# Reworked start of the kernel: first modulation vectors computed on column tiles of the PE, norm kept in temporaries, PE order fixed by hand, background work rebalanced

A Trainium2 kernel in Tile, reviewed for correctness before it was run.

## The reference

~~~python
import jax
import jax.numpy as jnp
from jax import lax
import numpy as np
D_MODEL = 1024
BATCH = 1
SEQ = 256
DEPTH = 2
GRID_W = 64
CTX_LEN = 256
N_MIXERS = 3
MIX_CONV = 0
MIX_ATTN = 1
MIX_MLSTM = 2
NORM_EPS = 1e-6
FFN_HIDDEN = 2816
CONV_WIDTH = 3
ATTN_HEAD_DIM = 128
ATTN_Q_HEADS = D_MODEL // ATTN_HEAD_DIM
ATTN_KV_HEADS = 2
ATTN_GROUP = ATTN_Q_HEADS // ATTN_KV_HEADS
ATTN_Q_DIM = ATTN_Q_HEADS * ATTN_HEAD_DIM
ATTN_KV_DIM = ATTN_KV_HEADS * ATTN_HEAD_DIM
ATTN_QKV_DIM = ATTN_Q_DIM + 2 * ATTN_KV_DIM
Q_BLOCK = 128
ROPE_THETA = 10000.0
MLSTM_HEADS = 4
MLSTM_DV = D_MODEL // MLSTM_HEADS
MLSTM_DK = MLSTM_DV // 2
MLSTM_CHUNK = 64
MLSTM_KD = MLSTM_HEADS * MLSTM_DK
MLSTM_N_GATES = 4 * MLSTM_HEADS
MLSTM_KVG_DIM = MLSTM_KD + D_MODEL + MLSTM_N_GATES
MLSTM_IN_DIM = MLSTM_KVG_DIM + MLSTM_KD + D_MODEL
kernel_name = 'hybrid_conv_gqa_mlstm_dit'
def _ctx_read_at_or_after(i):
    return any((j % N_MIXERS) != MIX_CONV for j in range(i, DEPTH))
def _rms(t, g):
    t32 = t.astype(jnp.float32)
    y = t32 * lax.rsqrt(jnp.mean(t32 * t32, axis=-1, keepdims=True) + NORM_EPS)
    return y.astype(t.dtype) * g
def _modulate(t, g, shift, scale):
    return _rms(t, g) * (1 + scale) + shift
def _swiglu(h, w13, w2):
    gte, up = jnp.split(h @ w13, 2, axis=-1)
    return (jax.nn.silu(gte) * up) @ w2
def _dwconv3(t, k):
    rhs = k[:, None, :].astype(t.dtype)
    pad = CONV_WIDTH // 2
    return lax.conv_general_dilated(t, rhs, window_strides=(1,), padding=[(pad, pad)],
                                    dimension_numbers=('NWC', 'WIO', 'NWC'),
                                    feature_group_count=t.shape[-1])
def _short_conv_mixer(h, w_in, k, w_out):
    bgate, cgate, xv = jnp.split(h @ w_in, 3, axis=-1)
    return (bgate * _dwconv3(cgate * xv, k)) @ w_out
def _axial_rope_tables(n_tok, dtype):
    rows = n_tok // GRID_W
    row = jnp.repeat(jnp.arange(rows), GRID_W).astype(jnp.float32)
    col = jnp.tile(jnp.arange(GRID_W), rows).astype(jnp.float32)
    seg = ATTN_HEAD_DIM // 2
    inv = ROPE_THETA ** (-jnp.arange(seg // 2, dtype=jnp.float32) / (seg // 2))
    ang_r = row[:, None] * inv
    ang_c = col[:, None] * inv
    ang = jnp.concatenate([ang_r, ang_r, ang_c, ang_c], axis=-1)
    return jnp.cos(ang).astype(dtype), jnp.sin(ang).astype(dtype)
def _apply_rope(t, cos, sin):
    ts = t.reshape(t.shape[:-1] + (2, 2, ATTN_HEAD_DIM // 4))
    rot = jnp.stack([-ts[..., 1, :], ts[..., 0, :]], axis=-2).reshape(t.shape)
    return t * cos[:, None, :] + rot * sin[:, None, :]
def _attend(q, k, v):
    s = jnp.einsum('bqhgd,bkhd->bhgqk', q, k).astype(jnp.float32) * (ATTN_HEAD_DIM ** -0.5)
    p = jax.nn.softmax(s, axis=-1).astype(v.dtype)
    return jnp.einsum('bhgqk,bkhd->bqhgd', p, v)
def _gqa_mixer(h, hc, with_ctx_out, w_qkv, q_g, k_g, w_o, cos, sin):
    bsz, t = h.shape[:2]
    tc = hc.shape[1]
    w_q, w_kv = w_qkv[:, :ATTN_Q_DIM], w_qkv[:, ATTN_Q_DIM:]
    def proj_q(u):
        return _rms((u @ w_q).reshape(u.shape[0], u.shape[1], ATTN_Q_HEADS, ATTN_HEAD_DIM), q_g)
    def proj_kv(u):
        kv = u @ w_kv
        kk = _rms(kv[..., :ATTN_KV_DIM].reshape(u.shape[0], u.shape[1], ATTN_KV_HEADS, ATTN_HEAD_DIM), k_g)
        vv = kv[..., ATTN_KV_DIM:].reshape(u.shape[0], u.shape[1], ATTN_KV_HEADS, ATTN_HEAD_DIM)
        return kk, vv
    q = _apply_rope(proj_q(h), cos, sin)
    k, v = proj_kv(h)
    k = _apply_rope(k, cos, sin)
    kc, vc = proj_kv(hc)
    k_all = jnp.concatenate([kc, k], axis=1)
    v_all = jnp.concatenate([vc, v], axis=1)
    nblk = t // Q_BLOCK
    qb = q.reshape(bsz, nblk, Q_BLOCK, ATTN_KV_HEADS, ATTN_GROUP, ATTN_HEAD_DIM).swapaxes(0, 1)
    ob = lax.map(lambda qi: _attend(qi, k_all, v_all), qb)
    y = ob.swapaxes(0, 1).reshape(bsz, t, D_MODEL) @ w_o
    yc = None
    if with_ctx_out:
        qc = proj_q(hc).reshape(bsz, tc, ATTN_KV_HEADS, ATTN_GROUP, ATTN_HEAD_DIM)
        yc = _attend(qc, kc, vc).reshape(bsz, tc, D_MODEL) @ w_o
    return y, yc
def _mlstm_scan(q, k, v, ig, fg, state):
    with_out = q is not None
    bsz, t, nh = ig.shape
    L = MLSTM_CHUNK
    nc = t // L
    def chunks(a):
        return a.reshape((bsz, nc, L) + a.shape[2:]).swapaxes(0, 1)
    causal = jnp.tril(jnp.ones((L, L), dtype=bool))
    def step(carry, xs):
        C, n, m = carry
        if with_out:
            qc, kc, vc, ic, fc = xs
        else:
            kc, vc, ic, fc = xs
        A = jnp.cumsum(jax.nn.log_sigmoid(fc), axis=1)
        A_end = A[:, -1]
        w_end = A_end[:, None] - A + ic
        m_new = jnp.maximum(A_end + m, jnp.max(w_end, axis=1))
        e_end = jnp.exp(w_end - m_new[:, None])
        decay = jnp.exp(A_end + m - m_new)
        C_new = decay[..., None, None] * C + jnp.einsum('bsh,bshd,bshv->bhdv', e_end, kc, vc)
        n_new = decay[..., None] * n + jnp.einsum('bsh,bshd->bhd', e_end, kc)
        if not with_out:
            return (C_new, n_new, m_new), None
        Dm = A[:, :, None] - A[:, None] + ic[:, None]
        Dm = jnp.where(causal[None, :, :, None], Dm, -jnp.inf)
        inter = A + m[:, None]
        m_t = jnp.maximum(jnp.max(Dm, axis=2), inter)
        w = jnp.exp(Dm - m_t[:, :, None])
        s = jnp.einsum('bthd,bshd->btsh', qc, kc) * w
        sc = jnp.exp(inter - m_t)
        h_num = jnp.einsum('btsh,bshv->bthv', s, vc) + sc[..., None] * jnp.einsum('bthd,bhdv->bthv', qc, C)
        nq = jnp.sum(s, axis=2) + sc * jnp.einsum('bthd,bhd->bth', qc, n)
        hh = h_num / jnp.maximum(jnp.abs(nq), jnp.exp(-m_t))[..., None]
        return (C_new, n_new, m_new), hh
    xs = (chunks(k), chunks(v), chunks(ig), chunks(fg))
    if with_out:
        xs = (chunks(q),) + xs
    state, hs = lax.scan(step, state, xs)
    if with_out:
        hs = hs.swapaxes(0, 1).reshape(bsz, t, nh, MLSTM_DV)
    return state, hs
def _mlstm_split_kvg(p, b_gate):
    bsz, t = p.shape[:2]
    k = p[..., :MLSTM_KD].reshape(bsz, t, MLSTM_HEADS, MLSTM_DK).astype(jnp.float32) * (MLSTM_DK ** -0.5)
    v = p[..., MLSTM_KD:MLSTM_KD + D_MODEL].reshape(bsz, t, MLSTM_HEADS, MLSTM_DV).astype(jnp.float32)
    g = (p[..., MLSTM_KD + D_MODEL:MLSTM_KVG_DIM] + b_gate.reshape(-1)).astype(jnp.float32)
    return k, v, g.reshape(bsz, t, 4, MLSTM_HEADS)
def _mlstm_split_qo(p):
    bsz, t = p.shape[:2]
    q = p[..., MLSTM_KVG_DIM:MLSTM_KVG_DIM + MLSTM_KD].reshape(bsz, t, MLSTM_HEADS, MLSTM_DK).astype(jnp.float32)
    return q, p[..., MLSTM_KVG_DIM + MLSTM_KD:]
def _rev(a, d):
    return jnp.flip(a, axis=1) if d == 1 else a
def _mlstm_out(hh, o, norm_g, w_o):
    bsz, t = hh.shape[:2]
    hn = _rms(hh.astype(o.dtype), norm_g.reshape(MLSTM_HEADS, MLSTM_DV)).reshape(bsz, t, D_MODEL)
    return (jax.nn.sigmoid(o) * hn) @ w_o
def _mlstm_mixer(h, hc, with_ctx_out, w_in, b_gate, norm_g, w_o):
    bsz = h.shape[0]
    p = h @ w_in
    k, v, g = _mlstm_split_kvg(p, b_gate)
    q, o = _mlstm_split_qo(p)
    if with_ctx_out:
        pc = hc @ w_in
        qc, oc = _mlstm_split_qo(pc)
    else:
        pc = hc @ w_in[:, :MLSTM_KVG_DIM]
        qc, oc = None, None
    kc, vc, gc = _mlstm_split_kvg(pc, b_gate)
    zero = (jnp.zeros((bsz, MLSTM_HEADS, MLSTM_DK, MLSTM_DV), jnp.float32),
            jnp.zeros((bsz, MLSTM_HEADS, MLSTM_DK), jnp.float32),
            jnp.zeros((bsz, MLSTM_HEADS), jnp.float32))
    lat_out, ctx_out = [], []
    for d in range(2):
        ig, fg = 2 * d, 2 * d + 1
        st_ctx, y_ctx = _mlstm_scan(_rev(qc, d) if with_ctx_out else None, _rev(kc, d), _rev(vc, d),
                                    _rev(gc[:, :, ig], d), _rev(gc[:, :, fg], d), zero)
        _, y_lat = _mlstm_scan(_rev(q, d), _rev(k, d), _rev(v, d),
                               _rev(g[:, :, ig], d), _rev(g[:, :, fg], d), st_ctx)
        lat_out.append(_rev(y_lat, d))
        if with_ctx_out:
            ctx_out.append(_rev(y_ctx, d))
    y = _mlstm_out(lat_out[0] + lat_out[1], o, norm_g, w_o)
    yc = _mlstm_out(ctx_out[0] + ctx_out[1], oc, norm_g, w_o) if with_ctx_out else None
    return y, yc
def setup_inputs(seed: int = 0) -> dict:
    key = jax.random.key(seed)
    keys = list(jax.random.split(key, 32))
    f32 = jnp.float32
    def nk():
        return keys.pop()
    def w(shape, fan_in, scale=1.0):
        return jax.random.normal(nk(), shape, f32) * (scale * fan_in ** -0.5)
    n_conv = sum(1 for i in range(DEPTH) if i % N_MIXERS == MIX_CONV)
    n_attn = sum(1 for i in range(DEPTH) if i % N_MIXERS == MIX_ATTN)
    n_mlstm = sum(1 for i in range(DEPTH) if i % N_MIXERS == MIX_MLSTM)
    D = D_MODEL
    gate_bias = jnp.concatenate([
        -3.0 + 0.1 * jax.random.normal(nk(), (n_mlstm, 1, MLSTM_HEADS), f32),
        3.0 + 3.0 * jax.random.uniform(nk(), (n_mlstm, 1, MLSTM_HEADS), f32),
        -3.0 + 0.1 * jax.random.normal(nk(), (n_mlstm, 1, MLSTM_HEADS), f32),
        3.0 + 3.0 * jax.random.uniform(nk(), (n_mlstm, 1, MLSTM_HEADS), f32)], axis=1)
    return {
        'x': jax.random.normal(nk(), (BATCH, SEQ, D), f32),
        'c': jax.random.normal(nk(), (BATCH, D), f32),
        'ctx': jax.random.normal(nk(), (BATCH, CTX_LEN, D), f32),
        'c_ctx': jax.random.normal(nk(), (D,), f32),
        'mod_w': w((DEPTH, D, 9 * D), D, 0.5),
        'mod_b': 0.02 * jax.random.normal(nk(), (DEPTH, 9 * D), f32),
        'norm_g': 1.0 + 0.05 * jax.random.normal(nk(), (DEPTH, 3, D), f32),
        'ffn_w13': w((DEPTH, 2, D, 2 * FFN_HIDDEN), D),
        'ffn_w2': w((DEPTH, 2, FFN_HIDDEN, D), FFN_HIDDEN),
        'conv_w_in': w((n_conv, D, 3 * D), D),
        'conv_k': w((n_conv, CONV_WIDTH, D), CONV_WIDTH),
        'conv_w_out': w((n_conv, D, D), D),
        'attn_w_qkv': w((n_attn, D, ATTN_QKV_DIM), D),
        'attn_q_g': 1.0 + 0.05 * jax.random.normal(nk(), (n_attn, ATTN_HEAD_DIM), f32),
        'attn_k_g': 1.0 + 0.05 * jax.random.normal(nk(), (n_attn, ATTN_HEAD_DIM), f32),
        'attn_w_o': w((n_attn, D, D), D),
        'mlstm_w_in': w((n_mlstm, D, MLSTM_IN_DIM), D),
        'mlstm_b_gate': gate_bias,
        'mlstm_norm_g': 1.0 + 0.05 * jax.random.normal(nk(), (n_mlstm, D), f32),
        'mlstm_w_o': w((n_mlstm, D, D), D),
    }
def reference(x, c, ctx, c_ctx, mod_w, mod_b, norm_g, ffn_w13, ffn_w2,
              conv_w_in, conv_k, conv_w_out,
              attn_w_qkv, attn_q_g, attn_k_g, attn_w_o,
              mlstm_w_in, mlstm_b_gate, mlstm_norm_g, mlstm_w_o):
    bsz, n_tok, _ = x.shape
    cos, sin = _axial_rope_tables(n_tok, x.dtype)
    lat, cx = x, ctx
    counters = [0, 0, 0]
    for i in range(DEPTH):
        kind = i % N_MIXERS
        j = counters[kind]
        counters[kind] += 1
        ctx_out = _ctx_read_at_or_after(i + 1)
        if not _ctx_read_at_or_after(i):
            cx = None
        mod = (jax.nn.silu(c) @ mod_w[i] + mod_b[i]).reshape(bsz, 3, 3, 1, D_MODEL)
        modc = (jax.nn.silu(c_ctx) @ mod_w[i] + mod_b[i]).reshape(3, 3, D_MODEL)
        lat = lat + 0.5 * mod[:, 0, 2] * _swiglu(_modulate(lat, norm_g[i, 0], mod[:, 0, 0], mod[:, 0, 1]), ffn_w13[i, 0], ffn_w2[i, 0])
        if cx is not None:
            cx = cx + 0.5 * modc[0, 2] * _swiglu(_modulate(cx, norm_g[i, 0], modc[0, 0], modc[0, 1]), ffn_w13[i, 0], ffn_w2[i, 0])
        h = _modulate(lat, norm_g[i, 1], mod[:, 1, 0], mod[:, 1, 1])
        hc = _modulate(cx, norm_g[i, 1], modc[1, 0], modc[1, 1]) if cx is not None else None
        if kind == MIX_CONV:
            y = _short_conv_mixer(h, conv_w_in[j], conv_k[j], conv_w_out[j])
            yc = _short_conv_mixer(hc, conv_w_in[j], conv_k[j], conv_w_out[j]) if ctx_out else None
        elif kind == MIX_ATTN:
            y, yc = _gqa_mixer(h, hc, ctx_out, attn_w_qkv[j], attn_q_g[j], attn_k_g[j], attn_w_o[j], cos, sin)
        else:
            y, yc = _mlstm_mixer(h, hc, ctx_out, mlstm_w_in[j], mlstm_b_gate[j], mlstm_norm_g[j], mlstm_w_o[j])
        lat = lat + mod[:, 1, 2] * y
        if ctx_out:
            cx = cx + modc[1, 2] * yc
            cx = cx + 0.5 * modc[2, 2] * _swiglu(_modulate(cx, norm_g[i, 2], modc[2, 0], modc[2, 1]), ffn_w13[i, 1], ffn_w2[i, 1])
        else:
            cx = None
        lat = lat + 0.5 * mod[:, 2, 2] * _swiglu(_modulate(lat, norm_g[i, 2], mod[:, 2, 0], mod[:, 2, 1]), ffn_w13[i, 1], ffn_w2[i, 1])
    return lat
_drawn_inputs = setup_inputs
def setup_inputs(seed=0):
    import zlib
    import numpy as np
    out = dict(_drawn_inputs(seed))
    spreads = {}
    factors = {'ctx': 3.815, 'attn_q_g': 8.0, 'attn_k_g': 8.0}
    for name, (base, spread) in spreads.items():
        noise = np.random.default_rng([zlib.crc32(name.encode()), seed]).standard_normal(out[name].shape)
        drawn = base * np.exp(spread * noise) if base else spread * noise
        out[name] = jnp.asarray(drawn.astype(out[name].dtype))
    for name, factor in factors.items():
        out[name] = (out[name] * factor).astype(out[name].dtype)
    return out
~~~

## The kernel before

This version passed the check below.

Parts that the change does not touch are left out, as marked.

~~~python
from contextlib import ExitStack
import numpy as np
import concourse.bass as bass
import concourse.tile as tile
from concourse import mybir
from concourse._compat import with_exitstack
F32 = mybir.dt.float32
F32R = mybir.dt.float32r
BF16 = mybir.dt.bfloat16
AF = mybir.ActivationFunctionType
ALU = mybir.AluOpType
AX = mybir.AxisListType
P = 128
D = 1024
KT = D // P
S = 256
T2 = 2 * S
NM = 22
THIRDS = (8, 7, 7)
AS_IS = {(0, 0): range(3, 8), (0, 1): (), (1, 0): ()}
HEADS = 8
KVH = 2
EPS = 1e-6
WARM = 36
FIRST_STEPS = (
    "W0 P11 P10 P00 N0 P01 N1 P12 W1 S M00 M10 M01 M11 D02 N2 M02 D13 W2 D03 M12 M20 M21 N3 "
    "M03 M22 M13 M23"
)
@with_exitstack
def hybrid_kernel(ctx: ExitStack, tc: tile.TileContext, a: dict, out: bass.AP):
    nc = tc.nc
    const = ctx.enter_context(tc.tile_pool(name="const", bufs=1))
    wp = ctx.enter_context(tc.tile_pool(name="wp", bufs=2))
    act = ctx.enter_context(tc.tile_pool(name="act", bufs=1))
    hop = ctx.enter_context(tc.tile_pool(name="hop", bufs=16))
    gp = ctx.enter_context(tc.tile_pool(name="gp", bufs=8))
    tp = ctx.enter_context(tc.tile_pool(name="tp", bufs=2))
    psm = ctx.enter_context(tc.tile_pool(name="psm", bufs=6, space=bass.MemoryType.PSUM))
    pss = ctx.enter_context(tc.tile_pool(name="pss", bufs=2, space=bass.MemoryType.PSUM))
    mp = ctx.enter_context(tc.tile_pool(name="mp", bufs=2))
# ... lines 41 to 44 left out
    def psum(s="ps"):
        return psm.tile([P, T2], F32, tag="mm", name=nm(s))
    def psmall(s="pq"):
        return pss.tile([P, T2], F32, tag="sm", name=nm(s))
    def cload(key, shape, eng=None):
        t = const.tile(list(shape), F32, name=key, tag=key)
        (eng or nc.scalar).dma_start(t, a[key])
        return t
    ccol = cload("ccol", [P, KT, 2])
    x = act.tile([P, KT, T2], F32, name="x", tag="x")
    for q in range(4):
        nc.sync.dma_start(x[:, 2 * q : 2 * q + 2, :], a["xT"][:, 2 * q : 2 * q + 2, :])
    modb = cload("modb", [P, 2, 72])
    normg = cload("normg", [P, 2, 3, KT])
    ident = cload("ident", [P, P])
    ones = const.tile([P, P], F32, name="ones", tag="ones")
    nc.vector.memset(ones, 1.0)
    eps_t = const.tile([P, 1], F32, name="eps_t", tag="eps_t")
    nc.vector.memset(eps_t, EPS)
    sccol = const.tile([P, KT, 2], F32, name="sccol", tag="sccol")
    nc.scalar.activation(out=sccol, in_=ccol, func=AF.Silu)
    scbc = mp.tile([P, 2, D], F32, name="scbc", tag="scbc", bufs=1)
    def load_raw(src, n=2048):
        raw = wp.tile([P, 2048], F32, name=nm("wr"), tag="wr", bufs=3)
        nc.sync.dma_start(raw[:, :n], src)
        return raw
    def split(hi, lo, src):
        nc.scalar.activation(out=hi, in_=src, func=AF.Copy)
        nc.vector.tensor_tensor(out=lo, in0=src, in1=hi.bitcast(F32), op=ALU.subtract)
    def half():
        return tuple(
            wp.tile([P, 1024], F32R, name=nm(t), tag=t, bufs=4) for t in ("wh", "wl")
        )
    def load_w(src, n=2048, fine=False):
        raw = load_raw(src, n)
        hs = [half() for _ in range(0, n, 1024)]
        cuts = (0, 1024, 512, 1536) if fine else range(0, n, 1024)
        step = 512 if fine else 1024
        for c in cuts:
            hi, lo = hs[c // 1024]
            d = slice(c % 1024, c % 1024 + min(step, n - c))
            split(hi[:, d], lo[:, d], raw[:, c : min(c + step, n)])
        return lambda o, w=P: tuple(t[:, o % 1024 : o % 1024 + w] for t in hs[o // 1024])
    def mm3(ps, w, m, first, last, more=False):
        wh, wl = w
        mh, ml = m
        kw = {"skip_group_check": True} if more else {}
        nc.tensor.matmul(ps, wh, mh, start=first, stop=False, **kw)
        nc.tensor.matmul(ps, wh, ml, start=False, stop=False, **kw)
        nc.tensor.matmul(ps, wl, mh, start=False, stop=last, **kw)
    modv = {}
    done = {}
    def mod_tile(l, ch):
        if (l, ch) not in modv:
            modv[l, ch] = const.tile([P, KT, 2], F32, name=f"mod{l}_{ch}", tag=f"mod{l}_{ch}")
            done[l, ch] = 0
        return modv[l, ch]
    def mod_unit(l, ch, pair, raw, j, v):
        mt = mod_tile(l, ch)
        kt = pair * 2 + j
        col = ch * KT + kt
        junk = mp.tile([P, D], BF16, name=nm("junk"), tag="junk", bufs=1)
        nc.vector.tensor_tensor_reduce(
            out=junk,
            in0=raw[:, j * D : j * D + D],
            in1=scbc[:, v, :],
            scale=1.0,
            scalar=modb[:, l, col : col + 1],
            op0=ALU.mult,
            op1=ALU.add,
            accum_out=mt[:, kt, v : v + 1],
        )
        done[l, ch] += 1
    def streams(l, ch):
        return 1 if l == 1 and ch >= 5 else 2
    def mod_job(l, ch, pair):
        mod_tile(l, ch)
        raw = load_raw(a["modT"][l, ch * 4 + pair])
# ... lines 123 to 129 left out
    def next_unit():
        if not units:
            l, ch, pair = jobs.pop(0)
            mod_tile(l, ch)
            raw = load_raw(a["modT"][l, ch * 4 + pair])
            units.extend(
                (l, ch, pair, raw, j, v) for j in range(2) for v in range(streams(l, ch))
            )
        mod_unit(*units.pop(0))
    def tick(n):
        owed[0] += n
        while (jobs or units) and owed[0] >= 1:
            owed[0] -= 1
            next_unit()
    def mod_ready(l, ch):
        while not ((l, ch) in done and done[l, ch] == 8 * streams(l, ch)):
            next_unit()
        return modv[l, ch]
    def scale_of(l, j):
        m = mod_ready(l, 3 * j + 1)
        t = const.tile([P, KT, 2], F32, name=f"A{l}{j}", tag=f"A{l}{j}")
        g = normg[:, l, j, :]
        for v in range(1 if (l, j) == (1, 2) else 2):
            nc.vector.scalar_tensor_tensor(
                out=t[:, :, v], in0=m[:, :, v], scalar=1.0, in1=g, op0=ALU.add, op1=ALU.mult
            )
        return t
    def gate_of(l, j):
# ... lines 158 to 160 left out
        t = const.tile([P, KT, 2], F32, name=f"G{l}{j}", tag=f"G{l}{j}")
        nv = 1 if (l, j) == (1, 2) else 2
        nc.vector.tensor_scalar(
            out=t[:, :, :nv], in0=m[:, :, :nv], scalar1=0.5, scalar2=None, op0=ALU.mult
        )
        return t
    accs = {}
    def square_add(k, c0, c1):
        n = c1 - c0
        sq = tp.tile([P, T2], F32, name=nm("sq"), tag="gm", bufs=3)
        nc.scalar.activation(out=sq[:, :n], in_=x[:, k, c0:c1], func=AF.Square)
        for s in range(2):
            if c0 <= s * S < c1:
                part = sq[:, s * S - c0 : s * S - c0 + S]
                if k == 0:
                    accs[s] = tp.tile([P, S], F32, name=nm("acc"), tag=f"acc{s}", bufs=1)
                    nc.vector.tensor_copy(accs[s], part)
                elif k < KT - 1:
                    nc.vector.tensor_tensor(out=accs[s], in0=accs[s], in1=part, op=ALU.add)
                else:
                    accs[s, "last"] = part
    def rms_inv(s, parts):
        pq = psmall("ss")
        for i in range(2):
            for n, t in enumerate(parts):
                nc.tensor.matmul(
                    pq[:, S + i : S + i + 1], t[:, i * P : i * P + P], ones[:, 0:1],
                    start=(n == 0), stop=(n == len(parts) - 1),
                )
        rs = tp.tile([P, 2], F32, name=nm("rs"), tag="rs")
        nc.scalar.activation(
            out=rs, in_=pq[:, S : S + 2], func=AF.Sqrt, scale=1.0 / D, bias=eps_t
        )
        ri = tp.tile([P, 2], F32, name=nm("ri"), tag="ri")
        nc.vector.reciprocal(ri, rs)
        for i in range(2):
            nc.tensor.matmul(
                pq[:, i * P : i * P + P], ri[:, i : i + 1].to_broadcast([P, P]), ident,
                start=True, stop=True,
            )
        return pq[:, :S]
    def scaled(s, k, A, ri):
        t = tp.tile([P, S], F32, name=nm("t"), tag="t", bufs=3)
        nc.vector.scalar_tensor_tensor(
            out=t, in0=x[:, k, s * S : s * S + S], scalar=A[:, k, s : s + 1], in1=ri,
            op0=ALU.mult, op1=ALU.mult,
        )
        return t
    def norm_k(s, k, h, A, B, ri, keep=None):
        hh, hl = pick(h, k, s * S, s * S + S)
        t = scaled(s, k, A, ri)
        b = B[:, k, s : s + 1]
        nc.scalar.activation(out=hh, in_=t, func=AF.Identity, bias=b)
        nc.vector.scalar_tensor_tensor(
            out=hl, in0=t, scalar=b, in1=hh.bitcast(F32), op0=ALU.add, op1=ALU.subtract
        )
        if keep is not None:
            nc.scalar.activation(out=keep, in_=t, func=AF.Identity, bias=b)
    def hot(s, dt=F32R):
        return hop.tile([P, 1024], dt, name=nm(s), tag="hop")
    class Plain:
        def __init__(self, w=T2):
            self.w, self.n = w, 1024 // w
            self.t = [(hot("hh"), hot("hl")) for _ in range(KT // self.n)]
        def at(self, k, c0, c1):
            o = (k % self.n) * self.w
            return tuple(t[:, o + c0 : o + c1] for t in self.t[k // self.n])
    def pick(h, k, c0, c1):
        return h.at(k, c0, c1)
    class Blocks:
        def __init__(self):
            self.raw, self.t = {}, {}
        def block(self, s, hf, A, B, ri, fine=False):
            raw = self.raw[hf, s] = hot("hr", F32)
            hi, lo = self.t["B", hf, s] = hot("bh"), hot("bl")
            for i in range(4):
                k = 4 * hf + i
                c = slice(i * S, i * S + S)
                t = scaled(s, k, A, ri)
                b = B[:, k, s : s + 1]
                if fine:
                    nc.scalar.activation(out=hi[:, c], in_=t, func=AF.Identity, bias=b)
                    nc.vector.scalar_tensor_tensor(
                        out=lo[:, c], in0=t, scalar=b, in1=hi[:, c].bitcast(F32),
                        op0=ALU.add, op1=ALU.subtract,
                    )
                nc.scalar.activation(out=raw[:, c], in_=t, func=AF.Identity, bias=b)
            if not fine:
                split(hi, lo, raw)
        def at(self, k, c0, c1):
            return self.blk(("B", k // 4, c0 // S), k % 4)
        def blk(self, key, k):
            return tuple(t[:, k * S : k * S + S] for t in self.t[key])
        def sums(self, n):
            r = self.raw
            b11, b12, b21, b22 = r[0, 0], r[0, 1], r[1, 0], r[1, 1]
            tt = nc.vector.tensor_tensor
            def keep(key, src):
                hi, lo = self.t[key] = hot("th"), hot("tl")
                split(hi, lo, src)
            if n == 0:
                tt(out=b11, in0=b12, in1=b11, op=ALU.subtract)
                keep("T1", b11)
            elif n == 1:
                tt(out=b12, in0=b22, in1=b12, op=ALU.add)
                tt(out=b22, in0=b22, in1=b11, op=ALU.add)
                keep("T2", b22)
            else:
                tt(out=b21, in0=b21, in1=b22, op=ALU.subtract)
                keep("T3", b12)
                keep("T4", b21)
    class FirstBlocks(Blocks):
        def __init__(self, h, raw):
            self.h, self.raw, self.t = h, raw, {}
        def at(self, k, c0, c1):
            return self.h.at(k, c0, c1)
        def blk(self, key, k):
            if key[0] == "B":
                return self.h.at(4 * key[1] + k, key[2] * S, key[2] * S + S)
            return super().blk(key, k)
        def sums(self):
            r = self.raw
            tt = nc.vector.tensor_tensor
            for key in ("T1", "T2", "T3", "T4"):
                self.t[key] = hot("th"), hot("tl")
            def keep(key, q, src):
                hi, lo = self.t[key]
                c = slice(q * T2, q * T2 + T2)
# ... lines 289 to 302 left out
    def new_pair(s):
        return (
            gp.tile([P, T2], F32R, name=nm(s + "h"), tag="gh"),
            gp.tile([P, T2], F32R, name=nm(s + "l"), tag="gl"),
        )
    pending = []
    def flush(n=9):
        while pending and n:
            pending.pop(0)()
            n -= 1
    def tail_norm(l, j, h):
        box = {}
        def tail(m, c0, c1):
            square_add(m, c0, c1)
            if m == KT - 1:
# ... lines 318 to 321 left out
                def inv():
                    return rms_inv(s, (accs[s], accs[s, "last"]))
                def rest(part, ri):
                    if isinstance(h, Blocks):
                        h.block(s, part, box["A"], box["B"], ri, fine=s == 0 and part == 0)
# ... lines 327 to 361 left out
    def ready():
        t = const.tile([P, 1], F32, name=nm("ready"), tag="ready")
        nc.scalar.activation(out=t, in_=accs[0][:, :1], func=AF.Sqrt)
    def project(ws, src, nk, gate, tail, tot, late, ev, between=()):
        def products(ps, w, ks, c0, c1):
            for k in ks:
# ... lines 368 to 397 left out
        if late:
# ... lines 399 to 401 left out
            for s in range(2):
                for i in range(2):
# ... lines 404 to 407 left out
                    finish(6 + i, ps, s * S, s * S + S, gate, tail)
    def w13_mm(pp, w, h, ks, c0, c1):
        for k in ks:
            mv = pick(h, k, c0, c1)
            for i in range(2):
                mm3(pp[i][:, c0:c1], w((1 - i) * 1024 + k * P), mv, k == 0, k == KT - 1)
    def w13_post(pp, g, c0, c1):
        n = c1 - c0
        sg = tp.tile([P, T2], F32, name=nm("sg"), tag="sg", bufs=3)
        nc.scalar.activation(out=sg[:, :n], in_=pp[0][:, :n], func=AF.Silu)
        gm = tp.tile([P, T2], F32, name=nm("gm"), tag="gm", bufs=3)
        nc.vector.tensor_tensor(out=gm[:, :n], in0=sg[:, :n], in1=pp[1][:, :n], op=ALU.mult)
        split(g[0][:, c0:c1], g[1][:, c0:c1], gm[:, :n])
    class Pair:
        def __init__(self, src, h):
            self.h, self.w = h, {}
            self.raw = load_raw(src)
            self.keep(("A11", "A12"), self.raw[:, 1024:])
        def keep(self, keys, part):
            hi, lo = half()
            split(hi, lo, part)
            for i, key in enumerate(keys):
                self.w[key] = [t[:, i * T2 : i * T2 + T2] for t in (hi, lo)]
        def sums(self, n):
            a21, a22, a11, a12 = (self.raw[:, i * T2 : i * T2 + T2] for i in range(4))
            tt = nc.vector.tensor_tensor
            if n == 0:
                self.sm = sm = wp.tile([P, 2048], F32, name=nm("ws"), tag="ws", bufs=1)
# ... lines 436 to 447 left out
            self.w["A22"] = [
                wp.tile([P, T2], F32R, name=nm(t), tag=t, bufs=2) for t in ("w4h", "w4l")
            ]
            split(*self.w["A22"], a22)
        def prod(self, ps, wk, hk, first=True):
            for k in range(4):
                w = tuple(t[:, k * P : k * P + P] for t in self.w[wk])
                mm3(ps, w, self.h.blk(hk, k), first and k == 0, k == 3, True)
        def head(self):
# ... lines 457 to 459 left out
            self.sg = tp.tile([P, T2], F32, name=nm("sg"), tag="sg", bufs=3)
# ... lines 461 to 463 left out
        def five(self):
            self.prod(self.q1, "S1", "T1")
            self.gm = tp.tile([P, T2], F32, name=nm("gm"), tag="gm", bufs=3)
            nc.scalar.copy(self.gm[:, S:], self.q1)
        def six(self):
            self.prod(self.p, "S2", "T2", False)
            nc.scalar.copy(self.sg[:, S:], self.p)
            self.prod(self.q1, "S4", ("B", 1, 1), False)
            nc.vector.tensor_tensor(out=self.sg, in0=self.q, in1=self.sg, op=ALU.add)
            nc.scalar.activation(out=self.sg, in_=self.sg, func=AF.Silu)
        def seven(self):
            self.prod(self.p, "S3", "T3", False)
            nc.vector.tensor_tensor(
                out=self.u[:, S:], in0=self.p, in1=self.gm[:, S:], op=ALU.add
            )
        def four(self, g):
            self.prod(self.p, "A22", "T4", False)
            nc.vector.tensor_tensor(out=self.gm, in0=self.sg, in1=self.u, op=ALU.mult)
            split(g[0], g[1], self.gm)
    def ffn(l, b, h, tot, gate, tail, gs=(), ev=1.5):
        gs = list(gs)
        i0 = 0
        for t, n in enumerate(THIRDS):
            between = ()
            if tot == T2:
                heads = []
                if t == 0 and not gs:
                    w = [load_w(a["w13"][l, b, 0])]
                    gs = [new_pair("g") for _ in range(2)]
                    pp = [(psum("pg"), psum("pu")) for _ in range(2)]
                    w13_mm(pp[0], w[0], h, range(KT), 0, S)
                    flush()
                    w.append(load_w(a["w13"][l, b, 1]))
                    w13_mm(pp[1], w[1], h, range(KT), 0, S)
                    h.sums(0)
                    w13_mm(pp[0], w[0], h, range(KT), S, T2)
                    w13_post(pp[0], gs[0], 0, T2)
                    heads.append(Pair(a["w13"][l, b, 2], h))
                    h.sums(1)
                    heads[0].sums(0)
                    w13_mm(pp[1], w[1], h, range(KT), S, T2)
                    w13_post(pp[1], gs[1], 0, T2)
                    heads[0].head()
                    h.sums(2)
                    heads[0].sums(1)
                prev = None
                for i in range(len(gs), n):
                    if t == 0 and not heads and i in AS_IS[l, b]:
                        w = load_w(a["w13"][l, b, i])
                        pp = psum("pg"), psum("pu")
                        if prev:
                            prev.seven()
                        w13_mm(pp, w, h, range(4), 0, T2)
                        if prev:
                            gs.append(new_pair("g"))
                            prev.four(gs[-1])
                            prev = None
                        w13_mm(pp, w, h, range(4, KT), 0, T2)
                        gs.append(new_pair("g"))
                        w13_post(pp, gs[-1], 0, T2)
                        if "T1" not in h.t:
                            h.sums()
                        else:
                            tick(5)
                        continue
                    if heads:
                        pr = heads.pop(0)
                    else:
                        pr = Pair(a["w13"][l, b, i0 + i], h)
                        pr.sums(0)
                        pr.sums(1)
                        pr.head()
                    pr.five()
                    if prev:
                        prev.seven()
                    pr.six()
                    if prev:
                        gs.append(new_pair("g"))
                        prev.four(gs[-1])
                    prev = pr
                def last():
                    gs.append(new_pair("g"))
                    prev.four(gs[-1])
                between = (prev.seven, last) if prev else ()
            else:
                for i in range(n):
                    w = load_w(a["w13"][l, b, i0 + i])
                    gs.append(new_pair("g"))
                    pp = psum("pg"), psum("pu")
                    w13_mm(pp, w, h, range(KT), 0, tot)
                    w13_post(pp, gs[i], 0, tot)
                    tick(1)
            i0 += n
            box = {}
            def ws2(m):
                if m // 2 not in box:
                    src = a["w2a"][l, b, m // 2] if t == 0 else a["w2b"][l, b, t - 1, m // 2]
                    box[m // 2] = load_raw(src, 2 * n * P)
                raw = box[m // 2]
                o = (m % 2) * n * P
                hi, lo = half()
                split(hi[:, : n * P], lo[:, : n * P], raw[:, o : o + n * P])
                return lambda k: (hi[:, k * P : k * P + P], lo[:, k * P : k * P + P])
            cur = gs
            end = t == len(THIRDS) - 1
            project(
                ws2, lambda k, c0, c1: (cur[k][0][:, c0:c1], cur[k][1][:, c0:c1]), n,
                gate, tail if end else None, tot, 2 if end and tot == T2 else 0, ev, between,
            )
            gs = []
    def lazy_gate(l, j):
        box = []
        def get():
            if not box:
                box.append(gate_of(l, j))
            return box[0]
        return get
    h = Plain()
    h32 = {}
    idle = psmall("idle")
    for _ in range(WARM):
        nc.tensor.matmul(idle[:, :P], ones, ones, start=True, stop=True)
    for k in range(KT):
        square_add(k, 0, T2)
    ris = []
    for s in range(2):
        ris.append(tp.tile([P, S], F32, name=nm("ris"), tag=f"ris{s}", bufs=1))
        nc.scalar.copy(ris[s], rms_inv(s, (accs[s], accs[s, "last"])))
    A00 = const.tile([P, KT, 2], F32, name="A00", tag="A00")
    B00 = mod_tile(0, 0)
    sb1 = const.tile([P, KT], F32, name="sb1", tag="sb1")
    nc.vector.tensor_scalar(
        out=sb1, in0=modb[:, 0, KT : 2 * KT], scalar1=1.0, scalar2=None, op0=ALU.add
    )
    def both(t):
        return t.unsqueeze(2).to_broadcast([P, 2, 2])
    def mod_pe(ch, q):
        raw = load_raw(a["mod0"][ch, q])
        pr = psmall("pr")
        for k in range(KT):
            nc.tensor.matmul(
                pr[:2, :S], sccol[:, k, :], raw[:, k * S : k * S + S],
                start=(k == 0), stop=(k == KT - 1),
            )
        row = tp.tile([P, S], F32, name=nm("row"), tag="t", bufs=3)
        nc.scalar.copy(row[:2, :], pr[:2, :S])
        for j in range(2):
            nc.tensor.matmul(
                pr[:, S + 2 * j : S + 2 * j + 2], row[:2, j * P : j * P + P], ident[:2, :2],
                start=True, stop=True,
            )
        k2 = slice(2 * q, 2 * q + 2)
        nc.vector.tensor_tensor(
            out=(A00 if ch else B00)[:, k2, :],
            in0=pr[:, S : S + 4].rearrange("p (k v) -> p k v", v=2),
            in1=both(sb1[:, k2] if ch else modb[:, 0, k2]),
            op=ALU.add,
        )
    def norm_q(q):
        k2 = slice(2 * q, 2 * q + 2)
        nc.vector.tensor_tensor(
            out=A00[:, k2, :], in0=A00[:, k2, :], in1=both(normg[:, 0, 0, k2]), op=ALU.mult
        )
        for k in range(2 * q, 2 * q + 2):
            for s in range(2):
                if (q, s) not in h32:
                    h32[q, s] = gp.tile([P, T2], F32, name=nm("hr"), tag="gl" if s else "gh")
                norm_k(s, k, h, A00, B00, ris[s], h32[q, s][:, (k % 2) * S : (k % 2) * S + S])
    pps = [(psum("pg"), psum("pu")) for _ in range(3)]
    def mod_dve(ch, q):
        mod_job(0, ch, q)
        if ch:
            k2 = slice(2 * q, 2 * q + 2)
            nc.vector.tensor_scalar(
                out=A00[:, k2, :], in0=modv[0, 1][:, k2, :], scalar1=1.0, scalar2=None,
                op0=ALU.add,
            )
    ws, gs0 = {}, []
    def load_sc():
        for v in range(2):
            nc.sync.dma_start(scbc[:, v, :], a["c2"][v : v + 1, :].to_broadcast([P, D]))
            nc.scalar.activation(out=scbc[:, v, :], in_=scbc[:, v, :], func=AF.Silu)
    def first_w(i):
        if i < 2:
            ws[i] = load_w(a["w13"][0, 0, i], fine=True)
            return
        raw = load_raw(a["w13"][0, 0, i])
        parts = [new_pair("w") for _ in range(4)]
        for j in (0, 2, 1, 3):
            split(*parts[j], raw[:, j * T2 : j * T2 + T2])
        ws[i] = lambda o: tuple(t[:, o % T2 : o % T2 + P] for t in parts[o // T2])
    steps = {
        "P": mod_pe,
        "D": mod_dve,
        "S": load_sc,
        "W": first_w,
        "N": norm_q,
        "M": lambda i, q: w13_mm(pps[i], ws[i], h, range(2 * q, 2 * q + 2), 0, T2),
    }
    for step in FIRST_STEPS.split():
        steps[step[0]](*(int(c) for c in step[1:]))
    done[0, 0] = done[0, 1] = 16
    h = FirstBlocks(h, h32)
    for i in range(3):
        gs0.append(new_pair("g"))
        w13_post(pps[i], gs0[i], 0, T2)
    convk = cload("convk", [P, 3, KT])
    qg = cload("qg", [P, 1])
    kg = cload("kg", [P, 1])
    cosT = cload("cosT", [P, S])
    sinT = cload("sinT", [P, S])
    hn = Plain()
    ffn(0, 0, h, T2, lazy_gate(0, 0), tail_norm(0, 1, hn), gs0)
    h = hn
    zs = []
    for m in range(KT):
        wcx = load_w(a["cw_cx"][m])
        if m % 2 == 0:
            wb = load_w(a["cw_b"][m // 2])
        pc, pv, pb = psum("pc"), psum("pv"), psum("pb")
        for c0, c1 in ((0, S), (S, T2)) if m == 0 else ((0, T2),):
            groups = ((pv, wcx, P), (pc, wcx, 0), (pb, wb, (m % 2) * P))
            if m == 0:
                order = [(k, *g) for k in range(KT) for g in groups]
            else:
                order = [(k, *g) for g in groups for k in range(KT)]
            for n, (k, ps, w, off) in enumerate(order):
# ... lines 691 to 693 left out
        xv = tp.tile([P, T2], F32, name=nm("xv"), tag="sg", bufs=3)
        nc.scalar.copy(xv, pv)
        u = tp.tile([P, T2], F32, name=nm("u"), tag="gm", bufs=3)
        nc.vector.tensor_tensor(out=u, in0=xv, in1=pc, op=ALU.mult)
        d = tp.tile([P, T2], F32, name=nm("d"), tag="gm", bufs=3)
        nc.vector.tensor_scalar(
            out=d, in0=u, scalar1=convk[:, 1, m : m + 1], scalar2=None, op0=ALU.mult
        )
        u2 = u.rearrange("p (s t) -> p s t", s=2)
        d2 = d.rearrange("p (s t) -> p s t", s=2)
        nc.vector.scalar_tensor_tensor(
            out=d2[:, :, 1:], in0=u2[:, :, : S - 1], scalar=convk[:, 0, m : m + 1],
            in1=d2[:, :, 1:], op0=ALU.mult, op1=ALU.add,
        )
        nc.vector.scalar_tensor_tensor(
            out=d2[:, :, : S - 1], in0=u2[:, :, 1:], scalar=convk[:, 2, m : m + 1],
            in1=d2[:, :, : S - 1], op0=ALU.mult, op1=ALU.add,
        )
        z = tp.tile([P, T2], F32, name=nm("z"), tag="sg", bufs=3)
        nc.vector.tensor_tensor(out=z, in0=d, in1=pb, op=ALU.mult)
        zs.append(new_pair("z"))
        split(zs[m][0], zs[m][1], z)
        tick(6)
    def by_pairs(key):
        box = {}
        def ws(m):
            if m // 2 not in box:
                box[m // 2] = load_w(a[key][m // 2])
            w = box[m // 2]
            return lambda k: w(k * 256 + (m % 2) * P)
        return ws
    hn = Blocks()
    project(
        by_pairs("cw_out"), lambda k, c0, c1: (zs[k][0][:, c0:c1], zs[k][1][:, c0:c1]), KT,
        lazy_gate(0, 1), tail_norm(0, 2, hn), T2, 2, 1.5,
    )
    h = hn
# ... lines 731 to 736 left out
    ap = ctx.enter_context(tc.tile_pool(name="ap", bufs=2))
    pqs = pss.tile([P, T2], F32, tag="sm", name="pqs")
    def sums(ps, c):
        sq = tp.tile([P, T2], F32, name=nm("sq"), tag="gm", bufs=3)
# ... lines 741 to 746 left out
    def rotate(ps, gain, n):
        kn = hot("kn", F32)[:, :T2]
        nc.scalar.activation(out=kn, in_=ps, func=AF.Identity, scale=gain)
        rt = tp.tile([P, T2], F32, name=nm("rt"), tag="sg", bufs=3)
# ... lines 751 to 756 left out
        kc = tp.tile([P, T2], F32, name=nm("kc"), tag="gm", bufs=3)
# ... lines 758 to 801 left out
    rms = ap.tile([P, 24], F32, name="rms", tag="rms", bufs=1)
    rq = ap.tile([P, 24], F32, name="rq", tag="rq", bufs=1)
# ... lines 804 to 844 left out
    scq = ap.tile([P, 16], F32, name="scq", tag="scq", bufs=1)
# ... lines 846 to 850 left out
    def scores(hd):
        kv = hd // (HEADS // KVH)
        r_ = []
        for qt in range(2):
            o = (hd % 2) * S + qt * P
            ps = psum("psc")
            mm3(ps, tuple(t[:, o : o + P] for t in qs[hd // 2]), ks[kv], True, True)
            ci = hd * 2 + qt
            mx = ap.tile([P, 1], F32, name=nm("mx"), tag="mx", bufs=4)
            nc.vector.reduce_max(mx, ps, axis=AX.X)
            nb = ap.tile([P, 1], F32, name=nm("nb"), tag="nb", bufs=4)
# ... lines 862 to 865 left out
            e = tp.tile([P, T2], F32, name=nm("e"), tag="sg", bufs=3)
            sm = ap.tile([P, 1], F32, name=nm("sm"), tag="smx", bufs=4)
            nc.scalar.activation(
                out=e, in_=ps, func=AF.Exp, scale=scq[:, ci : ci + 1], bias=nb, accum_out=sm
            )
            r = ap.tile([P, 1], F32, name=nm("r"), tag="r", bufs=4)
            nc.vector.reciprocal(r, sm)
            if qt == 0:
                pn2 = hot("pn", F32)
            pn = pn2[:, qt * T2 : qt * T2 + T2]
            nc.gpsimd.tensor_scalar(out=pn, in0=e, scalar1=r, scalar2=None, op0=ALU.mult)
            r_.append(pn)
        return r_
    def turn(pn):
        pth, ptl = (hot(t).rearrange("p (b q) -> p b q", q=S) for t in ("pth", "ptl"))
        for qt in range(2):
            pt = psum("pt")
            for kt in range(4):
                nc.tensor.transpose(
                    pt[:, kt * P : kt * P + P], pn[qt][:, kt * P : kt * P + P], ident
                )
            split(
                pth[:, :, qt * P : qt * P + P], ptl[:, :, qt * P : qt * P + P],
                pt.rearrange("p (k q) -> p k q", k=4),
            )
        return pth, ptl
    aos, at = [], []
    def mix(hd, pt):
        kv = hd // (HEADS // KVH)
        if hd % 2 == 0:
            t = hot("a")
            at.append((t[:, :T2], t[:, T2:]))
        po = psum("pav")
        for kt in range(4):
            vw = tuple(t[:, kv * P : kv * P + P] for t in vs[kt])
            mm3(po[:, :S], vw, (pt[0][:, kt, :], pt[1][:, kt, :]), kt == 0, kt == 3)
        o = (hd % 2) * S
        ah, al = (t[:, o : o + S] for t in at[-1])
        split(ah, al, po[:, :S])
        aos.append((ah, al))
    pns, pts = {0: scores(0)}, {}
    v_proj(2)
    v_proj(3)
    tick(1)
    pns[1] = scores(1)
    for hd in range(HEADS):
        if hd + 2 < HEADS:
            pns[hd + 2] = scores(hd + 2)
        pts[hd] = turn(pns.pop(hd))
        if hd:
            mix(hd - 1, pts.pop(hd - 1))
        tick(0.5)
    mix(HEADS - 1, pts.pop(HEADS - 1))
    hn = Plain(S)
    project(
        by_pairs("wo"), lambda k, c0, c1: aos[k], KT, lazy_gate(1, 1), tail_norm(1, 2, hn), S, 0, 1.2,
    )
    ffn(
        1, 1, hn, S, lazy_gate(1, 2),
        lambda m, c0, c1: nc.sync.dma_start(out[m], x[:, m, :S]),
    )
def _layout(inp):
    f = lambda k: np.asarray(inp[k])
    d = {}
    def kp(w, width):
        k, n = w.shape
        v = w.reshape(k // P, P, n // width, width).transpose(2, 1, 0, 3)
        return v.reshape(n // width, P, (k // P) * width)
    tok = np.concatenate([f("x")[0], f("ctx")[0]], axis=0)
    d["xT"] = tok.T.reshape(KT, P, T2).transpose(1, 0, 2)
    d["c2"] = np.stack([f("c")[0], f("c_ctx")], axis=0)
    d["ccol"] = d["c2"].reshape(2, KT, P).transpose(2, 1, 0)
    mw = f("mod_w")
    m0 = mw[0][:, : 2 * D].reshape(KT, P, 2, 4, S)
    d["mod0"] = m0.transpose(2, 3, 1, 0, 4).reshape(2, 4, P, 2048)
    d["modT"] = mw.transpose(0, 2, 1).reshape(2, 36, 2, P, D).transpose(0, 1, 3, 2, 4).reshape(2, 36, P, 2048)
    d["modb"] = f("mod_b").reshape(2, 72, P).transpose(2, 0, 1)
# ... lines 943 to 948 left out
    d["w2a"] = w2[:, :, :, :, :, :n0].reshape(2, 2, 4, P, 2 * n0 * P)
    d["w2b"] = np.stack(
        [
            w2[:, :, :, :, :, n0 + i * n1 : n0 + i * n1 + n1].reshape(2, 2, 4, P, 2 * n1 * P)
# ... lines 953 to 965 left out
    d["wv"] = kp(wqkv[:, D + 256 :], 256)[0]
    d["wo"] = kp(f("attn_w_o")[0], 256)
    d["qg"] = f("attn_q_g")[0].reshape(P, 1)
    d["kg"] = f("attn_k_g")[0].reshape(P, 1)
    pos = np.arange(S)
    inv = np.float32(10000.0) ** (-np.arange(32, dtype=np.float32) / np.float32(32))
    ar = (pos // 64).astype(np.float32)[:, None] * inv
    ac = (pos % 64).astype(np.float32)[:, None] * inv
    ang = np.concatenate([ar, ar, ac, ac], axis=-1).astype(np.float32)
    d["cosT"] = np.cos(ang).T
    sign = np.where(np.arange(P) % 64 < 32, -1.0, 1.0).astype(np.float32)
    d["sinT"] = np.sin(ang).T * sign[:, None]
    d["ident"] = np.eye(P, dtype=np.float32)
    return {k: np.ascontiguousarray(v) for k, v in d.items()}
def kernel(**inputs):
    import concourse.bacc as _bacc
    from concourse.bass_utils import run_bass_kernel_spmd as _run
    nc = _bacc.Bacc("TRN2", target_bir_lowering=False, num_devices=1, dynamic_dma_scratch_size=1024)
    arrays, args = {}, {}
    for name, v in _layout(inputs).items():
        arrays[f"in_{name}"] = v
        args[name] = nc.dram_tensor(
            f"in_{name}", v.shape, mybir.dt.from_np(v.dtype), kind="ExternalInput"
        ).ap()
    out = nc.dram_tensor("out_lat", (KT, P, S), F32, kind="ExternalOutput").ap()
    with tile.TileContext(nc) as tc:
        hybrid_kernel(tc, args, out)
    r = _run(nc, [arrays], core_ids=[0])
    got = r.results[0]["out_lat"].reshape(D, S)
    return np.ascontiguousarray(got.T).reshape(1, S, D)
~~~

## The change

The opening phase is rebuilt so that the tensor engine waits less before the first FFN. All eight quarters of the first shift and scale vectors are now computed on the PE. Each uses four 32-column tiles of the array side by side, and a small `rowsum` matmul then adds the four partial rows and turns them into columns. The raw normalised copies needed for the later block sums move off the critical path into `copy_q`. The PE order of this phase is pinned with `tc.manual_schedule`, and the `tick` amounts are retuned to match.

~~~diff
--- before.py
+++ after.py
@@ -21,11 +21,12 @@
 HEADS = 8
 KVH = 2
 EPS = 1e-6
 WARM = 36
+FILL = 8
 FIRST_STEPS = (
-    "W0 P11 P10 P00 N0 P01 N1 P12 W1 S M00 M10 M01 M11 D02 N2 M02 D13 W2 D03 M12 M20 M21 N3 "
-    "M03 M22 M13 M23"
+    "P10 P00 T10 T00 N0 F W0 M00 W1 P11 P01 T11 T01 N1 H0 M10 W2 M01 P12 H1 M11 P02 T12 T02 "
+    "N2 M20 H2 M21 P13 P03 T13 T03 N3 M02 M12 M22 H3 M03 M13 M23 S"
 )
 @with_exitstack
 def hybrid_kernel(ctx: ExitStack, tc: tile.TileContext, a: dict, out: bass.AP):
     nc = tc.nc
@@ -60,10 +61,12 @@
     ones = const.tile([P, P], F32, name="ones", tag="ones")
     nc.vector.memset(ones, 1.0)
     eps_t = const.tile([P, 1], F32, name="eps_t", tag="eps_t")
     nc.vector.memset(eps_t, EPS)
-    sccol = const.tile([P, KT, 2], F32, name="sccol", tag="sccol")
-    nc.scalar.activation(out=sccol, in_=ccol, func=AF.Silu)
+    sccol = const.tile([P, KT, 32], F32, name="sccol", tag="sccol")
+    nc.vector.memset(sccol, 0.0)
+    nc.scalar.activation(out=sccol[:, :, :2], in_=ccol, func=AF.Silu)
+    rowsum = cload("rowsum", [P, 2])
     scbc = mp.tile([P, 2, D], F32, name="scbc", tag="scbc", bufs=1)
     def load_raw(src, n=2048):
         raw = wp.tile([P, 2048], F32, name=nm("wr"), tag="wr", bufs=3)
         nc.sync.dma_start(raw[:, :n], src)
@@ -178,9 +181,9 @@
                 elif k < KT - 1:
                     nc.vector.tensor_tensor(out=accs[s], in0=accs[s], in1=part, op=ALU.add)
                 else:
                     accs[s, "last"] = part
-    def rms_inv(s, parts):
+    def rms_sum(s, parts):
         pq = psmall("ss")
         for i in range(2):
             for n, t in enumerate(parts):
                 nc.tensor.matmul(
@@ -192,31 +195,35 @@
             out=rs, in_=pq[:, S : S + 2], func=AF.Sqrt, scale=1.0 / D, bias=eps_t
         )
         ri = tp.tile([P, 2], F32, name=nm("ri"), tag="ri")
         nc.vector.reciprocal(ri, rs)
+        return pq, ri
+    def rms_all(pq, ri):
         for i in range(2):
             nc.tensor.matmul(
                 pq[:, i * P : i * P + P], ri[:, i : i + 1].to_broadcast([P, P]), ident,
                 start=True, stop=True,
             )
         return pq[:, :S]
-    def scaled(s, k, A, ri):
-        t = tp.tile([P, S], F32, name=nm("t"), tag="t", bufs=3)
+    def rms_inv(s, parts):
+        return rms_all(*rms_sum(s, parts))
+    def scaled(s, k, A, ri, t=None):
+        if t is None:
+            t = tp.tile([P, S], F32, name=nm("t"), tag="t", bufs=3)
         nc.vector.scalar_tensor_tensor(
             out=t, in0=x[:, k, s * S : s * S + S], scalar=A[:, k, s : s + 1], in1=ri,
             op0=ALU.mult, op1=ALU.mult,
         )
         return t
-    def norm_k(s, k, h, A, B, ri, keep=None):
+    def norm_k(s, k, h, A, B, ri, t=None):
         hh, hl = pick(h, k, s * S, s * S + S)
-        t = scaled(s, k, A, ri)
+        t = scaled(s, k, A, ri, t)
         b = B[:, k, s : s + 1]
         nc.scalar.activation(out=hh, in_=t, func=AF.Identity, bias=b)
         nc.vector.scalar_tensor_tensor(
             out=hl, in0=t, scalar=b, in1=hh.bitcast(F32), op0=ALU.add, op1=ALU.subtract
         )
-        if keep is not None:
-            nc.scalar.activation(out=keep, in_=t, func=AF.Identity, bias=b)
+        return t
     def hot(s, dt=F32R):
         return hop.tile([P, 1024], dt, name=nm(s), tag="hop")
     class Plain:
         def __init__(self, w=T2):
@@ -520,12 +527,9 @@
                             prev = None
                         w13_mm(pp, w, h, range(4, KT), 0, T2)
                         gs.append(new_pair("g"))
                         w13_post(pp, gs[-1], 0, T2)
-                        if "T1" not in h.t:
-                            h.sums()
-                        else:
-                            tick(5)
+                        tick(5)
                         continue
                     if heads:
                         pr = heads.pop(0)
                     else:
@@ -579,38 +583,44 @@
             return box[0]
         return get
     h = Plain()
     h32 = {}
-    idle = psmall("idle")
-    for _ in range(WARM):
-        nc.tensor.matmul(idle[:, :P], ones, ones, start=True, stop=True)
+    idle = psum("idle")
+    def fill(n):
+        for _ in range(n):
+            nc.tensor.matmul(idle[:, :P], ones, ones, start=True, stop=True)
     for k in range(KT):
         square_add(k, 0, T2)
-    ris = []
-    for s in range(2):
-        ris.append(tp.tile([P, S], F32, name=nm("ris"), tag=f"ris{s}", bufs=1))
-        nc.scalar.copy(ris[s], rms_inv(s, (accs[s], accs[s, "last"])))
     A00 = const.tile([P, KT, 2], F32, name="A00", tag="A00")
     B00 = mod_tile(0, 0)
     sb1 = const.tile([P, KT], F32, name="sb1", tag="sb1")
     nc.vector.tensor_scalar(
         out=sb1, in0=modb[:, 0, KT : 2 * KT], scalar1=1.0, scalar2=None, op0=ALU.add
     )
     def both(t):
         return t.unsqueeze(2).to_broadcast([P, 2, 2])
+    rows = {}
     def mod_pe(ch, q):
-        raw = load_raw(a["mod0"][ch, q])
-        pr = psmall("pr")
+        raws = []
+        for i in range(2):
+            raws.append(hot("pm", F32))
+            nc.sync.dma_start(raws[i], a["mod0"][ch, q, :, i * 1024 : i * 1024 + 1024])
+        pr = psum("pr") if (ch, q) == (1, 0) else psmall("pr")
         for k in range(KT):
+            g = 32 * (k % 4)
+            o = k % 4 * S
             nc.tensor.matmul(
-                pr[:2, :S], sccol[:, k, :], raw[:, k * S : k * S + S],
-                start=(k == 0), stop=(k == KT - 1),
-            )
-        row = tp.tile([P, S], F32, name=nm("row"), tag="t", bufs=3)
-        nc.scalar.copy(row[:2, :], pr[:2, :S])
+                pr[g : g + 32, :S], sccol[:, k, :], raws[k // 4][:, o : o + S],
+                start=(k < 4), stop=(k >= 4), tile_position=(0, g),
+            )
+        row = tp.tile([P, T2], F32, name=nm("row"), tag="gm", bufs=3)
+        nc.scalar.copy(row[:, :S], pr[:, :S])
+        rows[ch, q] = pr, row
+    def mod_turn(ch, q):
+        pr, row = rows[ch, q]
         for j in range(2):
             nc.tensor.matmul(
-                pr[:, S + 2 * j : S + 2 * j + 2], row[:2, j * P : j * P + P], ident[:2, :2],
+                pr[:, S + 2 * j : S + 2 * j + 2], row[:, j * P : j * P + P], rowsum,
                 start=True, stop=True,
             )
         k2 = slice(2 * q, 2 * q + 2)
         nc.vector.tensor_tensor(
@@ -625,20 +635,26 @@
             out=A00[:, k2, :], in0=A00[:, k2, :], in1=both(normg[:, 0, 0, k2]), op=ALU.mult
         )
         for k in range(2 * q, 2 * q + 2):
             for s in range(2):
-                if (q, s) not in h32:
-                    h32[q, s] = gp.tile([P, T2], F32, name=nm("hr"), tag="gl" if s else "gh")
-                norm_k(s, k, h, A00, B00, ris[s], h32[q, s][:, (k % 2) * S : (k % 2) * S + S])
-    pps = [(psum("pg"), psum("pu")) for _ in range(3)]
-    def mod_dve(ch, q):
-        mod_job(0, ch, q)
-        if ch:
-            k2 = slice(2 * q, 2 * q + 2)
-            nc.vector.tensor_scalar(
-                out=A00[:, k2, :], in0=modv[0, 1][:, k2, :], scalar1=1.0, scalar2=None,
-                op0=ALU.add,
-            )
+                t = None
+                if k % 2:
+                    t = tp.tile([P, T2], F32, name=nm("t"), tag="sg", bufs=3)[:, :S]
+                ts[k, s] = norm_k(s, k, h, A00, B00, ris[s], t)
+    def copy_q(q):
+        for s in range(2):
+            h32[q, s] = gp.tile([P, T2], F32, name=nm("hr"), tag="gl" if s else "gh")
+            for k in range(2 * q, 2 * q + 2):
+                nc.scalar.activation(
+                    out=h32[q, s][:, (k % 2) * S : (k % 2) * S + S], in_=ts[k, s],
+                    func=AF.Identity, bias=B00[:, k, s : s + 1],
+                )
+    pps = {}
+    ris, ts = [], {}
+    def first_mm(i, q):
+        if q == 0:
+            pps[i] = psum("pg"), psum("pu")
+        w13_mm(pps[i], ws[i], h, range(2 * q, 2 * q + 2), 0, T2)
     ws, gs0 = {}, []
     def load_sc():
         for v in range(2):
             nc.sync.dma_start(scbc[:, v, :], a["c2"][v : v + 1, :].to_broadcast([P, D]))
@@ -653,28 +669,39 @@
             split(*parts[j], raw[:, j * T2 : j * T2 + T2])
         ws[i] = lambda o: tuple(t[:, o % T2 : o % T2 + P] for t in parts[o // T2])
     steps = {
         "P": mod_pe,
-        "D": mod_dve,
+        "T": mod_turn,
+        "F": lambda: fill(FILL),
+        "H": copy_q,
         "S": load_sc,
         "W": first_w,
         "N": norm_q,
-        "M": lambda i, q: w13_mm(pps[i], ws[i], h, range(2 * q, 2 * q + 2), 0, T2),
+        "M": first_mm,
     }
-    for step in FIRST_STEPS.split():
-        steps[step[0]](*(int(c) for c in step[1:]))
+    with tc.manual_schedule(engines={mybir.EngineType.PE}):
+        fill(WARM)
+        sums = [rms_sum(s, (accs[s], accs[s, "last"])) for s in range(2)]
+        for step in FIRST_STEPS.split():
+            if step == "P00":
+                for s in range(2):
+                    ris.append(tp.tile([P, S], F32, name=nm("ris"), tag=f"ris{s}", bufs=1))
+                    nc.scalar.copy(ris[s], rms_all(*sums[s]))
+            steps[step[0]](*(int(c) for c in step[1:]))
     done[0, 0] = done[0, 1] = 16
     h = FirstBlocks(h, h32)
     for i in range(3):
         gs0.append(new_pair("g"))
         w13_post(pps[i], gs0[i], 0, T2)
+    h.sums()
+    tick(6)
     convk = cload("convk", [P, 3, KT])
     qg = cload("qg", [P, 1])
     kg = cload("kg", [P, 1])
     cosT = cload("cosT", [P, S])
     sinT = cload("sinT", [P, S])
     hn = Plain()
-    ffn(0, 0, h, T2, lazy_gate(0, 0), tail_norm(0, 1, hn), gs0)
+    ffn(0, 0, h, T2, lazy_gate(0, 0), tail_norm(0, 1, hn), gs0, 1.8)
     h = hn
     zs = []
     for m in range(KT):
         wcx = load_w(a["cw_cx"][m])
@@ -905,21 +932,21 @@
         aos.append((ah, al))
     pns, pts = {0: scores(0)}, {}
     v_proj(2)
     v_proj(3)
-    tick(1)
+    tick(2)
     pns[1] = scores(1)
     for hd in range(HEADS):
         if hd + 2 < HEADS:
             pns[hd + 2] = scores(hd + 2)
         pts[hd] = turn(pns.pop(hd))
         if hd:
             mix(hd - 1, pts.pop(hd - 1))
-        tick(0.5)
+        tick(0.75)
     mix(HEADS - 1, pts.pop(HEADS - 1))
     hn = Plain(S)
     project(
-        by_pairs("wo"), lambda k, c0, c1: aos[k], KT, lazy_gate(1, 1), tail_norm(1, 2, hn), S, 0, 1.2,
+        by_pairs("wo"), lambda k, c0, c1: aos[k], KT, lazy_gate(1, 1), tail_norm(1, 2, hn), S, 0, 0,
     )
     ffn(
         1, 1, hn, S, lazy_gate(1, 2),
         lambda m, c0, c1: nc.sync.dma_start(out[m], x[:, m, :S]),
@@ -975,8 +1002,9 @@
     d["cosT"] = np.cos(ang).T
     sign = np.where(np.arange(P) % 64 < 32, -1.0, 1.0).astype(np.float32)
     d["sinT"] = np.sin(ang).T * sign[:, None]
     d["ident"] = np.eye(P, dtype=np.float32)
+    d["rowsum"] = (np.arange(P)[:, None] % 32 == np.arange(2)).astype(np.float32)
     return {k: np.ascontiguousarray(v) for k, v in d.items()}
 def kernel(**inputs):
     import concourse.bacc as _bacc
     from concourse.bass_utils import run_bass_kernel_spmd as _run
~~~

## The check

The check is the build for the chip, then a run in the instruction-level simulator with its race detector on. The run must end, and the outputs must be finite and agree with the reference within bounds. The ways it can end:

A. it passes
B. a data race: two accesses to the same memory (SBUF, PSUM or DRAM) that nothing orders, a PSUM bank conflict among them
C. a semaphore race: a wait that different increments can meet, or an increment or clear that is not ordered with a wait and can change what the wait sees
D. deadlock or hang: instructions wait on each other for ever, whether the build finds the cycle, the simulator stops, or the run times out
E. NaN or inf turns up in an output or on the way
F. wrong values: finite, but they differ from the reference by more than the check allows
G. a read of memory that was never written or still holds another tile's data, or an access out of bounds
H. the build refuses the kernel: no space, an operand or instruction that the hardware rules do not allow, or a check of the builder such as low-precision accumulation
I. the chip stops the program with an error

## The review, before the run

**Column-tiled `mod_pe` (least trusted).** Matmul `k` writes `pr[g : g + 32, :S]` with `g = 32 * (k % 4)`. Each quadrant gets two products, `k` and `k + 4`, with `start=(k < 4)` and `stop=(k >= 4)`.
- Four groups are open in one bank at once. The Trainium skill's PSUM page says a start clears the written bits only for the bank times the quadrants written, so the groups do not disturb each other.
- `tile_position=(0, g)` agrees with the output's start partition and with operands that start at partition 0.
- The remaining doubt is whether the builder or the group check accepts this for fp32 without `skip_group_check`.

**Uninitialised reads.** `nc.scalar.copy(row[:, :S], pr[:, :S])` reads 128 partitions. The stationary operand is 32 columns wide and `sccol` is zeroed before its first two columns are filled, so all four quadrants are written; rows with `p % 32 >= 2` are zero. `mod_turn` reads only `row[:, :256]`.

**Arithmetic of the turn.** `rowsum[p, v]` is 1 where `p % 32 == v`, so `row.T @ rowsum` adds partitions v, 32+v, 64+v and 96+v. `mod0` stores k-major blocks of 256, so `raws[k // 4]` at `k % 4 * S` is the right block. The second `start=True` in `mod_turn` clears bits, not data.

**PSUM slots, "mm" (6).** Written in order: idle, pr(1,0), then three pg/pu pairs, so eight tiles. `M20` needs two slots back. `idle` ends at step F and pr(1,0) ends with the add of T10, both earlier in PE order.

**PSUM slots, "sm" (2).** The two `ss` tiles fill both slots. P10 avoids a cycle by taking `psum("pr")`. `rms_all` and the `ris` copies are emitted before P00 asks for a slot. After that, at most two `pr` tiles are live, and each T pair precedes the next pair's need.

**Temporaries "t" and "sg" (3 each).** N0 keeps two of each until H0, and N1 comes before H0 in the code and wants two more. That makes four against three slots. H0 is scalar work that needs only N0's results, `B00` and free gp slots, so it can be scheduled ahead of the blocked part of N1. It is not on the pinned engine. N2 and N3 follow H1 and H2, so they fit.

**"gm" (3).** The last square is released by `rms_sum`. After that at most two `row` tiles wait for their turn.

**"hop" (16).** Sixteen `pm` tiles and eight `h` tiles pass through. First writes through P02 make exactly 16, and N2 reuses P10's slots, which are already consumed. The eight tiles of `h.sums()` join the eight of `h` after every `pm` tile is dead.

**"gh"/"gl" (8 each).** Four `h32` and four W2 parts fill each tag. `gs0` waits only for W2's parts, free after M23. The earlier `h.sums()` lowers the pressure.

**Weights.** Only W0, W1 and W2 use the three "wr" slots, and W0 and W1 fill the four "wh"/"wl" slots.

**PE order.** Every M step follows its W and N steps. M00, M10 and M20 allocate `pps` before later use, and each chain runs k = 0 to 7 with one start and one stop per half.

**Bank conflicts.** `rms_all` depends on `ri`, hence on the Sqrt read of the same bank. `mod_turn` depends on `row`, hence on the copy. Tile orders the rest.

**Background jobs.** `load_sc` precedes `tick(6)`, so `scbc` is written before any `mod_unit`. `mod_ready` completes whatever the ticks leave, and an `ev` of 0 should only defer work. No surviving visible code needs `modv[0, 1]`.

**SBUF space.** `sccol` grows by 960 bytes and `rowsum` adds a little. The visible tiles add up to about 221 KiB. The SBUF page gives 224 KiB active, less here a 1 KiB DMA scratch. It fits, but without much room.

**Numerics.** The path stays fp32 and only the summation order changes.

A 80%, B 2%, C 1%, D 5%, E 1%, F 3%, G 1%, H 6%, I 1%.

Forecast: A.

## The result

The version passed the check. It also gave the right result on a Trainium2 chip.

## Why

No run with a part left out is shown. The counts below explain the pass, and every "would have" is not run.

**PSUM slots under the pinned PE order.** The tag "sm" has two slots.
- In code order, two `rms_sum` calls open both `ss` tiles. P10 follows, then `rms_all` and the `ris` copies at the "P00" hook, then P00.
- The `ss` tiles are released only after `rms_all`, which stands behind P10 on the pinned PE.
- P10 is safe because of `psum("pr") if (ch, q) == (1, 0) else psmall("pr")`. With `psmall` there, P10's matmuls would wait for a slot whose holders need matmuls placed behind P10, which is a deadlock.
- Later `pr` tiles are taken two at a time. Each pair's T steps come before the next pair's first request.

The tag "mm" has six slots: `idle`, that one `pr`, and the pairs of M00 and M10. M20 takes two back. In PE order, `F` (the last use of `idle`) and T10 both precede M20.

**Four open groups in one bank.** `pr[g : g + 32, :S]` puts products `k` and `k + 4` into one quadrant, with `start=(k < 4)`. The PSUM page of the Trainium skill says a start clears bits over the bank times the quadrants written, so the four starts do not clear one another. Letting all eight products start would have dropped the sums of k = 0 to 3. The check accepted this form without `skip_group_check`.

**Rows nobody needs.** `nc.scalar.copy(row[:, :S], pr[:, :S])` reads all 128 partitions. The stationary operand has 32 columns, so every row is written, and `nc.vector.memset(sccol, 0.0)` makes the spare rows zero. Without the memset, unwritten SBUF would be NaN in the simulator.

**Turn.** `rowsum` is 1 where `p % 32` equals the stream, so each turn matmul adds the four partial rows and transposes in one step. Its `start=True` comes after the copy it depends on, and no later matmul accumulates into that tile.

**Kept temporaries.** N0 holds two "t" and two "sg" tiles until H0. N1 precedes H0 in the code and asks for two more of each, four against three slots. In code order the waiter, N1's second write of the tag, stands before H0, which frees the holder. The build succeeded, so at least one H0 copy per tag must have been scheduled first. That is possible because H0 runs on ScalarE and needs only N0's results, `B00` and free gp slots, and `engines={mybir.EngineType.PE}` leaves ScalarE free. Pinning ScalarE as well would have put N1's activation in front of H0 and closed the cycle.

**Other pools.** "hop" reaches exactly 16 at P02: twelve `pm` tiles and four of `h`. N2 then reuses tiles that P10's matmuls have finished with. "gh" and "gl" reach 8 each, four from `h32` and four from W2. `gs0` takes W2's slots, the last of which come free after M23, and `h.sums()` now releases `h32` before the loop over later pairs.

**Background work.** `load_sc` is the last step and `tick(6)` follows it, so `scbc` is written before any unit reads it. `mod_ready` finishes whatever the ticks leave. `done[0, 1] = 16` is set although `modv[0, 1]` no longer exists; the build shows that nothing looks it up.

**Not settled.** The use of `ev` inside `project` and part of `FirstBlocks.sums` are left out. The margin against the bounds, the SBUF room left and any gain in speed are not shown.

## On a chip

This version also gave the right result on a Trainium2 chip. A simulator pass alone would leave open whether silicon keeps written bits per bank and 32-partition quadrant as the four column tiles need; the PSUM page of the Trainium skill reports that as measured on trn2. Whether the filler matmuls and the fixed order save time is supported by nothing shown.

## The review in hindsight

The forecast was right. The deciding steps were the slot counts read against the pinned PE order: "P10 avoids a cycle by taking `psum("pr")`" and "H0 is scalar work that needs only N0's results". The second found the requests, on "t" and "sg", that come in the code before the release they need, and closed them by asking which engine was pinned.

The place it named as least trusted, the column-tiled `mod_pe`, was argued correctly from the quadrant rule. The only doubt left there, whether the builder or the group check takes the form without `skip_group_check`, could not be closed by the printed code; the check closed it.

The background-job paragraph was the thinnest. "No surviving visible code needs `modv[0, 1]`" and "an `ev` of 0 should only defer work" both lean on lines left out, and the review worded them accordingly.

## What to carry to other kernels

When one engine's order is fixed by hand, list each tag's requests and releases in that order, and check that no request stands in front of the instruction on that engine that frees its slot. For a release that comes later in the code than the waiter, check that neither it nor anything that must run ahead of it on its engine needs the waiter. When several accumulation groups are open at once in a PSUM bank, check that those that start share no 32-partition quadrant and start once each. If a later step reads all partitions, check that the unused rows are written with finite values.
